# A change to a kernel

A Trainium2 kernel in Tile for eight cores. Each change is traced through the code before it is run; then its result is given, and at the end why.

## The inputs

From the reference program:

~~~python
D_MODEL = 2048
BATCH = 1
SEQ = 256
DEPTH = 1
N_HEADS = 16
HEAD_DIM = D_MODEL // N_HEADS
N_KV_GROUPS = 4
GROUP_SIZE = N_HEADS // N_KV_GROUPS
Q_DIM = N_HEADS * HEAD_DIM
KV_DIM = N_KV_GROUPS * HEAD_DIM
CMP_LEN = 32
CMP_STRIDE = 16
SEL_BLOCK = 64
SEL_TOPN = 16
WINDOW = 512
Q_BLOCK = 64
SSM_CH = D_MODEL
SSM_GROUP = 16
SSM_NGROUPS = SSM_CH // SSM_GROUP
SSM_STATE = 64
DT_MIN = 1e-3
DT_MAX = 1e-1
D_FF = 4 * D_MODEL
EPS = 1e-6
NEG = -1e30
BIG = 1e6
PROJ_WIDTHS = [Q_DIM, KV_DIM, KV_DIM, KV_DIM, KV_DIM, KV_DIM, KV_DIM,
               3 * N_HEADS, SSM_CH, 2 * D_MODEL]
PROJ_COLS = sum(PROJ_WIDTHS)
PROJ_SPLITS = [int(v) for v in np.cumsum(PROJ_WIDTHS)[:-1]]
kernel_name = "hybrid_nsa_s5_gated_block"
~~~

The reference program's inputs, by name, type and shape, before any split over the cores:

~~~text
x: bfloat16 [1, 256, 2048]
c: bfloat16 [1, 2048]
w_ada: bfloat16 [1, 2048, 12288]
b_ada: bfloat16 [1, 12288]
g_mix: bfloat16 [1, 2048]
w_in: bfloat16 [1, 2048, 11312]
w_ck1: bfloat16 [1, 32, 128, 128]
w_ck2: bfloat16 [1, 128, 128]
pe_ck: bfloat16 [1, 32, 128]
w_cv1: bfloat16 [1, 32, 128, 128]
w_cv2: bfloat16 [1, 128, 128]
pe_cv: bfloat16 [1, 32, 128]
a_re: bfloat16 [1, 128, 64]
a_im: bfloat16 [1, 128, 64]
log_dt: bfloat16 [1, 128]
b_re: bfloat16 [1, 128, 64, 16]
b_im: bfloat16 [1, 128, 64, 16]
c_re: bfloat16 [1, 128, 16, 64]
c_im: bfloat16 [1, 128, 16, 64]
d_skip: bfloat16 [1, 2048]
w_glu: bfloat16 [1, 2048, 2048]
b_glu: bfloat16 [1, 2048]
w_out: bfloat16 [1, 2048, 2048]
g_mlp: bfloat16 [1, 2048]
w_up: bfloat16 [1, 2048, 8192]
w_down: bfloat16 [1, 8192, 2048]
g_final: bfloat16 [2048]
~~~

## The kernel

This version passes the check below. Parts that the changes do not touch are left out, as marked.

~~~python
from contextlib import ExitStack
import concourse.bass as bass
import concourse.tile as tile
from concourse import mybir
C8 = ("core_a", "core_b", "hbm")
F32 = mybir.dt.float32
BF = mybir.dt.bfloat16
HF = mybir.dt.float16
ALU = mybir.AluOpType
ACTF = mybir.ActivationFunctionType
AX = mybir.AxisListType
ET = mybir.EngineType
GROUPS = [list(range(8))]
D = 2048
T = 256
EPS = 1e-6
NEG = -1e30
MAGIC = 12582912.0
TWO_PI = 6.283185
INV_2PI = 0.15915494309189535
GELU_C = 0.7978845608028654
def input_shard_spec():
    return {
        "g_mix": (None, C8),
        "g_mlp": (None, C8),
# ... lines 26 to 40 left out
def probe(tc, name, ap):
    pass
def kernel(tc, ins, outs):
    nc = tc.nc
    vpid = nc.vector.partition_id()
    with (
        tc.sbuf_pool(name="wpool", bufs=10) as wp,
        tc.sbuf_pool(name="cpool", bufs=1) as cp,
        tc.psum_pool(name="ps", bufs=4) as pp,
    ):
        with tc.manual_schedule(engines={ET.PE, ET.Activation, ET.DVE, ET.Pool}):
            body(tc, nc, ins, outs, vpid, wp, cp, pp)
def body(tc, nc, ins, outs, vpid, wp, cp, pp):
    V, S, G, PE = nc.vector, nc.scalar, nc.gpsimd, nc.tensor
    def wt(shape, name, dt=BF):
        return wp.tile(shape, dt, name=name, tag="w")
    def ct(shape, name, dt=F32):
        return cp.tile(shape, dt, name=name)
    def qt(shape, name, dt=BF):
        return cp.tile(shape, dt, name=name, tag="c8", bufs=5)
    def st(shape, name, dt=BF):
        return cp.tile(shape, dt, name=name, tag="s5", bufs=7)
    def mt(shape, name, dt=F32):
        return cp.tile(shape, dt, name=name, tag="m", bufs=12)
    def et(shape, name, dt=F32):
        return cp.tile(shape, dt, name=name, tag="e2", bufs=2)
    def ps(shape, name, dt=F32):
        return pp.tile(shape, dt, name=name, tag="ps")
    def px(shape, name, dt=F32):
        return pp.tile(shape, dt, name=name, tag="px")
    def rows(name, cols):
        r = ins[name][:].rearrange("o (k p) n -> p (o k) n", p=128)
        return r[:, :, cols]
    w_in = ins["w_in"][:].rearrange("o (k p) n -> p (o k) n", p=128)
    w_ada = ins["w_ada"][:].rearrange("o (p k) n -> p (o k) n", p=128)
    LIMIT = 3
    big, gate = [], []
    def small(out, in_):
        nc.sync.dma_start(out=out, in_=in_)
    def load(out, in_, **kw):
        d = nc.sync.dma_start(out=out, in_=in_, **kw)
        if len(big) >= LIMIT:
            tc.add_manual_dep(
                d.ins, big[-LIMIT].ins.name,
                mybir.DependencyInfo(mybir.DependencyClass.Sync, mybir.DependencyReason.DATA),
                reason="loads in flight",
            )
        if gate:
            tc.add_manual_dep(
                d.ins, gate.pop().name,
                mybir.DependencyInfo(mybir.DependencyClass.Sync, mybir.DependencyReason.DATA),
                reason="the exchange goes first",
            )
        big.append(d)
        return d
    def halves(t, src):
        load(t[:, 0:8, :], src[:, 0:8, :])
        load(t[:, 8:16, :], src[:, 8:16, :])
# ... lines 99 to 105 left out
    gfin = ct([128, 256], "gfin", BF)
    ada_w = [None] * 6
    def load_ada(j):
        ada_w[j] = wt([128, 16, 256], f"ada_w{j}")
        halves(ada_w[j], w_ada[:, :, bass.ds(pid * 256 + j * D, 256)])
    def load_win(name, off, n=256):
        t = wt([128, 16, n], name)
        halves(t, w_in[:, :, bass.ds(off, n)])
        return t
# ... lines 115 to 126 left out
    small(c_sb[:], ins["c"][:].rearrange("o (p k) -> p (o k)", p=128))
    load_ada(0)
    small(prow[0:6, :], ins["b_ada"][:].rearrange("o (j n) -> (o j) n", j=6)[:, bass.ds(pid * 256, 256)])
    for j, nm in ((6, "g_mix"), (7, "g_mlp"), (8, "b_glu"), (9, "d_skip")):
# ... lines 131 to 136 left out
    cmp_all = ct([128, 8, 16], "cmp_all", HF)
    stack = ExitStack()
    cc = stack.enter_context(
        tc.collective(replica_groups=GROUPS, shared_outs=[ada1_all[:], ys_all[:], kv_all[:], cmp_all[:]], sems=4))
    ident = ct([128, 128], "ident", BF)
    G.memset(ident[:], 1.0)
    G.affine_select(out=ident[:], in_=ident[:], compare_op=ALU.is_equal, fill=0.0, base=0,
                    pattern=[[-1, 128]], channel_multiplier=1)
    identf = ct([128, 128], "identf", F32)
    G.tensor_copy(out=identf[:], in_=ident[:])
    identh = ct([128, 128], "identh", HF)
    G.tensor_copy(out=identh[:], in_=ident[:])
    ones = ct([128, 128], "ones", BF)
    G.memset(ones[:], 1.0)
    onesf = ct([128, 128], "onesf", F32)
    G.memset(onesf[:], 1.0)
    mneg = ct([128, 2, 128], "mneg", BF)
    G.memset(mneg[:], 0.0)
    G.affine_select(out=mneg[:], in_=mneg[:], compare_op=ALU.is_ge, fill=NEG, base=0,
                    pattern=[[0, 2], [-1, 128]], channel_multiplier=1)
    mcmp = ct([128, 2, 15], "mcmp", BF)
    G.memset(mcmp[:], 0.0)
    G.affine_select(out=mcmp[:], in_=mcmp[:], compare_op=ALU.is_ge, fill=NEG, base=-31,
                    pattern=[[128, 2], [-16, 15]], channel_multiplier=1)
    gmask = ct([128, 8], "gmask", F32)
    G.memset(gmask[:], 1.0)
    G.affine_select(out=gmask[:], in_=gmask[:], compare_op=ALU.is_ge, fill=0.0, base=0,
                    pattern=[[-16, 8]], channel_multiplier=1)
    G.affine_select(out=gmask[:], in_=gmask[:], compare_op=ALU.is_ge, fill=0.0, base=15,
                    pattern=[[16, 8]], channel_multiplier=-1)
    sgn = ct([128, 1], "sgn", F32)
    G.memset(sgn[0:64], 1.0)
    G.memset(sgn[64:128], -1.0)
    nidx = ct([128, 49], "nidx", F32)
    G.iota(nidx[:, 0:9], pattern=[[1, 9]], base=0, channel_multiplier=0, allow_small_or_imprecise_dtypes=True)
    G.iota(nidx[:, 9:17], pattern=[[-1, 8]], base=7, channel_multiplier=0, allow_small_or_imprecise_dtypes=True)
    G.iota(nidx[:, 17:49], pattern=[[8, 32]], base=0, channel_multiplier=0, allow_small_or_imprecise_dtypes=True)
    mhalf = ct([128, 2], "mhalf", F32)
    G.memset(mhalf[:], -0.5)
    swp = ct([128, 128], "swp", BF)
    G.tensor_copy(out=swp[:, 0:64], in_=ident[:, 64:128])
    G.tensor_copy(out=swp[:, 64:128], in_=ident[:, 0:64])
    perm = ct([128, 2, 128], "perm", HF)
    for r in range(2):
        for h in range(2):
            G.tensor_copy(out=perm[:, r, 64 * h : 64 * h + 64], in_=identh[:, r : 128 : 2])
    cmp = ct([128, 16], "cmp", HF)
# ... lines 184 to 189 left out
    tr = ps([128, 3, 16], "tr_a", BF)
    PE.transpose(tr[:, 0, :], are_n[:].rearrange("g i p -> g (i p)"), ident[0:16, 0:16])
    PE.transpose(tr[:, 1, :], aim_n[:].rearrange("g i p -> g (i p)"), ident[0:16, 0:16])
    PE.transpose(tr[:, 2, :], ldtb[:], ident[0:16, 0:16])
    A3 = ct([128, 3, 16], "A3", F32)
    V.tensor_copy(A3[:], tr[:])
    are, aim = A3[:, 0, :], A3[:, 1, :]
    dtt = ct([128, 16], "dtt", F32)
    S.activation(dtt[:], A3[:, 2, :], ACTF.Exp)
    for b in range(2):
        S.activation(xn[:, b, :], x_sb[:, b, :], ACTF.Square, accum_out=xss[:, b : b + 1])
    ad = ct([128, 16], "ad", F32)
    V.tensor_mul(ad[:], are, dtt[:])
# ... lines 203 to 206 left out
    rm = ct([128, 16], "rm", F32)
    V.tensor_scalar(out=rm[:], in0=rr[:], scalar1=MAGIC, scalar2=MAGIC, op0=ALU.add, op1=ALU.subtract)
    V.tensor_sub(rr[:], rr[:], rm[:])
    den = ct([128, 16], "den", F32)
# ... lines 211 to 213 left out
    V.tensor_add(den[:], den[:], t1[:])
    V.reciprocal(den[:], den[:])
    ph = qt([128, 2, 16, 49], "ph", F32)
    V.tensor_tensor(out=ph[:, 0], in0=rr[:].unsqueeze(2).to_broadcast([128, 16, 49]),
                    in1=nidx[:].unsqueeze(1).to_broadcast([128, 16, 49]), op=ALU.mult)
    V.tensor_scalar(out=ph[:, 1], in0=ph[:, 0], scalar1=0.25, scalar2=None, op0=ALU.add)
    sc = qt([128, 2, 16, 49], "sc", F32)
    V.tensor_scalar(out=sc[:], in0=ph[:], scalar1=MAGIC, scalar2=MAGIC, op0=ALU.add, op1=ALU.subtract)
    V.tensor_sub(ph[:], ph[:], sc[:])
    LB = st([128, 16, 16, 8], "LB", BF)
# ... lines 224 to 238 left out
    V.scalar_tensor_tensor(out=cond[:], in0=cth[:], scalar=1.0, in1=ch[:], op0=ALU.add, op1=ALU.mult)
# ... lines 240 to 242 left out
    G.tensor_copy(out=LB[:], in_=x1b[:].unsqueeze(3).to_broadcast([128, 16, 16, 8]))
    adn = mt([128, 16, 17], "adn", F32)
    G.tensor_tensor(out=adn[:], in0=ad[:].unsqueeze(2).to_broadcast([128, 16, 17]),
                    in1=nidx[:, 0:17].unsqueeze(1).to_broadcast([128, 16, 17]), op=ALU.mult)
    G.tensor_scalar(out=xvar[:], in0=xss[:], scalar1=1.0 / D, scalar2=EPS, op0=ALU.mult, op1=ALU.add)
    xr = ct([128, 2], "xr", F32)
    G.tensor_tensor(out=xr[:], in0=xvar[:], in1=mhalf[:, 0:2], op=ALU.pow)
    for b in range(2):
        V.tensor_scalar_mul(xn[:, b, :], x_sb[:, b, :], xr[:, b : b + 1])
    def ada_cols(out_ps, o, j):
        for h in range(2):
            for k in range(16):
                PE.matmul(out_ps[:, o + h : o + h + 1], ada_w[j][:, k, h * 128 : (h + 1) * 128],
                          cond[:, k : k + 1], start=(k == 0), stop=(k == 15))
# ... lines 257 to 259 left out
    def x_transposes(q):
        tps = px([128, 4, T], "tps", HF)
        for kk in range(4):
            k = 4 * q + kk
            for b in range(2):
                PE.transpose(tps[:, kk, b * 128 : (b + 1) * 128], xn[:, b, k * 128 : (k + 1) * 128], identh[:])
        xTp.append(tps)
# ... lines 267 to 271 left out
    bada = [cols[:, j, :] for j in range(6)]
# ... lines 273 to 276 left out
    V.scalar_tensor_tensor(out=ada1[:, 2:4], in0=ada1[:, 2:4], scalar=1.0, in1=gmix_c, op0=ALU.add, op1=ALU.mult)
# ... lines 278 to 284 left out
    G.tensor_copy(out=E1[:], in_=Yb[:, 0].unsqueeze(3).to_broadcast([128, 16, 16, 9]))
# ... lines 286 to 288 left out
    S.activation(B2[:], x2_ps[:].unsqueeze(3).to_broadcast([128, 16, 16, 8]), ACTF.Copy)
    inc = cc.remote_dma_broadcast_einops(ada1_all[:], ada1[:], remote_sem=cc.sems[0], repeat="R p f -> S p R f")
    first_send = [i for i in nc.cur_bb.bb.instructions if i.engine == mybir.EngineType.Pool][-1]
    cc.wait_inc(cc.sems[0], inc, acquire=[ada1_all[:]])
    gate.append(first_send)
    G.tensor_copy(out=Y2[:], in_=Yb[:, 1].unsqueeze(3).to_broadcast([128, 16, 16, 9]))
    cosT = mt([128, 16, 32], "cosT", F32)
    sinT = mt([128, 16, 32], "sinT", F32)
    G.tensor_copy(out=cosT[:], in_=sc[:, 1, :, 17:49])
    G.tensor_scalar(out=sinT[:], in0=sc[:, 0, :, 17:49], scalar1=sgn[:, 0:1], scalar2=None, op0=ALU.mult)
    dec = mt([128, 16, 32], "dec", F32)
    G.tensor_copy(out=dec[:], in_=mag[:, :, 8:9].to_broadcast([128, 16, 32]))
# ... lines 301 to 310 left out
    def load_compressor(lo):
        n1, n2, n3 = ("w_ck1", "w_ck2", "pe_ck") if lo else ("w_cv1", "w_cv2", "pe_cv")
        cnd = (pid < 4) if lo else (pid >= 4)
        src = ins[n1][0].rearrange("(h l) (d r) e -> h d l (r e)", h=2, r=2)
        for h in range(2):
            nc.sync.dma_start(out=c1w[64 * h : 64 * h + 64].rearrange("p l r e -> p l (r e)"), in_=src[h], cond=cnd)
        nc.sync.dma_start(out=c2w[:], in_=ins[n2][0], cond=cnd)
        nc.sync.dma_start(out=pe_n[:], in_=ins[n3][0].rearrange("(h l) d -> l h d", h=2), cond=cnd)
    load_compressor(True)
    w_q = load_win("w_q", pid * 256)
    w_gt = ct([128, 16, 6], "w_gt", BF)
# ... lines 322 to 325 left out
    w_glu = wt([128, 16, 256], "w_glu")
    halves(w_glu, rows("w_glu", slice(0, 256)))
    load_ada(2)
    load_ada(3)
    load_ada(4)
    w_out = wt([128, 16, 256], "w_out")
    halves(w_out, rows("w_out", slice(0, 256)))
    w_up = [wt([128, 16, 256], f"w_up{j}") for j in range(2)]
    def load_up(j, i):
        load(w_up[j][:, 8 * i : 8 * i + 8, :], rows("w_up", slice(j * 256, (j + 1) * 256))[:, 8 * i : 8 * i + 8, :])
    for j in range(2):
        load_up(j, 0)
        load_up(j, 1)
    w_dn = []
    wdv = ins["w_down"][:].rearrange("o (k p) n -> p (o k) n", p=128)
    def load_dn(j):
        t = wt([128, 2, D], f"w_dn{j}")
        for i in range(2):
            load(t[:, i, :], wdv[:, 2 * j + i, :])
        w_dn.append(t)
    def last_send():
        gate.append([i for i in nc.cur_bb.bb.instructions if i.engine == ET.Pool][-1])
    lre = mt([128, 16, 17], "lre", F32)
    lim = mt([128, 16, 17], "lim", F32)
    em1 = ct([128, 16], "em1", F32)
    V.scalar_tensor_tensor(out=em1[:], in0=mag[:, :, 1], scalar=1.0, in1=thalf[:], op0=ALU.add, op1=ALU.mult)
    V.tensor_mul(lre[:], mag[:], sc[:, 1, :, 0:17])
    V.tensor_mul(lim[:], mag[:], sc[:, 0, :, 0:17])
    nr = ct([128, 16], "nr", F32)
    V.tensor_mul(nr[:], em1[:], sc[:, 1, :, 1])
    V.scalar_tensor_tensor(out=nr[:], in0=sc[:, 1, :, 1], scalar=-1.0, in1=nr[:], op0=ALU.add, op1=ALU.add)
    cre = ct([128, 16], "cre", F32)
    ncim = ct([128, 16], "ncim", F32)
# ... lines 359 to 368 left out
    for k in range(16):
        r, h, q = k // 2, k % 2, k // 4
        a1s, sh1s = ada1_all[:, r, 2 + h : 3 + h], ada1_all[:, r, h : h + 1]
        if q in (0, 2):
            V.tensor_scalar(out=uT[:, k, :], in0=xTp[q][:, k % 4, :], scalar1=a1s, scalar2=sh1s, op0=ALU.mult, op1=ALU.add)
        else:
            S.activation(uT[:, k, :], xTp[q][:, k % 4, :], ACTF.Identity, bias=sh1s, scale=a1s)
    u1 = mt([128, 4, 16, 8], "u1", F32)
    mur = ct([128, 16, 8], "mur", BF)
# ... lines 378 to 391 left out
    def bc(a, n):
        return a[:].unsqueeze(2).to_broadcast([128, 16, 16, n])
    warm = ct([128, 16], "warm", F32)
# ... lines 395 to 398 left out
    for h in range(2):
        V.tensor_scalar_mul(dskd[:, h, :], ident[:], dskip_c[:, h : h + 1])
    def proj(p, w, h, ts_=slice(0, T)):
        for n, k in enumerate((0, 4, 1, 5, 2, 6, 3, 7, 8, 12, 9, 13, 10, 14, 11, 15)):
            PE.matmul(p, w[:, k, h * 128 : (h + 1) * 128], uT[:, k, ts_], start=(n == 0), stop=(n == 15))
# ... lines 404 to 420 left out
    LBT = qt([128, 16, 128], "LBT", BF)
# ... lines 422 to 425 left out
    U = mt([128, 2, 4, 2, 32], "U", BF)
# ... lines 427 to 435 left out
    inc = cc.remote_dma_broadcast_einops(kv_all[:].rearrange("p a g t -> p (a g t)").rearrange("p (r f) -> p r f", r=8),
                                         kv[:].rearrange("p i t -> p (i t)"), remote_sem=cc.sems[1], repeat="R p f -> S p R f")
    cc.wait_inc(cc.sems[1], inc, acquire=[kv_all[:]])
    S_ps = px([128, 16, 32], "S_ps")
    Q_ps = px([128, 16, 32], "Q_ps")
# ... lines 441 to 451 left out
    BD = st([128, 2, 8, 128], "BD", BF)
# ... lines 453 to 492 left out
    KX = mt([128, 2, 240], "KX", HF)
# ... lines 494 to 514 left out
    YI = mt([128, 2, 8, 32], "YI", F32)
# ... lines 516 to 519 left out
    def gelu_in(a, y):
        V.scalar_tensor_tensor(out=a, in0=y, scalar=0.044715, in1=y, op0=ALU.mult, op1=ALU.mult)
        V.scalar_tensor_tensor(out=a, in0=a, scalar=1.0, in1=y, op0=ALU.add, op1=ALU.mult)
# ... lines 523 to 528 left out
    V.tensor_scalar(out=hid[:], in0=hid_ps[:, 0:15], scalar1=hb[:, 0:1], scalar2=None, op0=ALU.add)
# ... lines 530 to 534 left out
        V.scalar_tensor_tensor(out=ys2[:, h].rearrange("p k s -> p s k"), in0=ga_[:, h], scalar=1.0, in1=yy[:, h], op0=ALU.add, op1=ALU.mult)
    inc = cc.remote_dma_broadcast_einops(ys_all[:].rearrange("p r h t -> p r (h t)"), ys2[:].rearrange("p h k s -> p (h k s)"),
                                         remote_sem=cc.sems[3], repeat="R p f -> S p R f")
    cc.wait_inc(cc.sems[3], inc, acquire=[ys_all[:]])
    hidg = ct([128, 15], "hidg", HF)
    V.scalar_tensor_tensor(out=hidg[:], in0=hia[:], scalar=1.0, in1=hid[:], op0=ALU.add, op1=ALU.mult)
# ... lines 541 to 546 left out
    inc = cc.remote_dma_broadcast_einops(cmp_all[:], cmp[:], remote_sem=cc.sems[2], repeat="R p f -> S p R f")
    cc.wait_inc(cc.sems[2], inc, acquire=[cmp_all[:]])
    stack.close()
    proj(q_ps[:, 1], w_q, 1)
    S.copy(qT[:], q_ps[:])
    gts = ct([128, 2, 6], "gts", F32)
    g_ps = ps([128, 2, 6], "gt_ps")
    for b in range(2):
        for k in range(16):
            PE.matmul(g_ps[:, b, :], uT[:, k, b * 128 : (b + 1) * 128], w_gt[:, k, :], start=(k == 0), stop=(k == 15))
    S.activation(gts[:], g_ps[:], ACTF.Tanh, scale=0.5)
    vg = vpid // 2
    kT = ct([128, 2, T], "kT", HF)
# ... lines 560 to 562 left out
    V.tensor_copy(vT[:], kva[:, :, 1, bass.ds(vg, 1), :].rearrange("p i o t -> p i (o t)"))
    V.tensor_scalar(out=gts[:], in0=gts[:], scalar1=0.5, scalar2=0.5, op0=ALU.mult, op1=ALU.add)
    v_ps = ps([128, 2, 2, 128], "v_ps", HF)
    for b in range(2):
        for i in range(2):
            PE.transpose(v_ps[:, b, i, :], vT[:, i, b * 128 : (b + 1) * 128], identh[:])
    v_sb = ct([128, 2, 256], "v_sb", BF)
    S.copy(v_sb[:], v_ps[:].rearrange("p b i d -> p b (i d)"))
    scale = 128.0 ** -0.5
    PT = st([128, 2, 2, 3, 128], "PT", BF)
    PTc = ct([15, 2, T], "PTc", BF)
# ... lines 574 to 578 left out
    for b in range(2):
        for hd in range(2):
            n = 128 * (b + 1)
            s_ps = px([128, 2, n], "s_ps")
            s_pss[b, hd] = s_ps
            for i in range(2):
                PE.matmul(s_ps[:, i, :], qT[:, hd, b * 128 : (b + 1) * 128], kT[:, i, 0:n], start=True, stop=False)
                PE.matmul(s_ps[:, i, n - 128 : n], ident[:], mneg[:, i, :], start=False, stop=True)
            V.tensor_reduce(out=mx[:, b, hd, 1:3], in_=s_ps[:], axis=AX.X, op=ALU.max)
        V.tensor_scalar(out=nb[:, b, :, 1:3], in0=mx[:, b, :, 1:3], scalar1=-scale, scalar2=1e20, op0=ALU.mult, op1=ALU.min)
    z2 = ct([128, 2, 2, 128], "z2", BF)
    z_all = qt([128, 2, 8, 256], "z_all")
    hA0 = st([128, 8, 2, 129], "hA0")
    hA1 = st([128, 8, 2, 128], "hA1")
    ss_all = [ct([128, 8], f"ss_all{b}", F32) for b in range(2)]
    rcvs = [st([128, 8, 256], f"rcv{b}") for b in range(2)]
    fins = [st([128, 8, 258], f"fin{b}") for b in range(2)]
    dsts = [z_all[:, 0], z_all[:, 1], hA0[:], hA1[:], ss_all[0][:], ss_all[1][:], rcvs[0][:], rcvs[1][:], fins[0][:], fins[1][:]]
    cc = stack.enter_context(tc.collective(replica_groups=GROUPS, shared_outs=dsts, sems=10))
    halves_ = [slice(0, 128), slice(128, 256)]
    bgh = ct([128, 2], "bgh", F32)
    V.tensor_scalar_mul(bgh[:], bglu_c, 0.5)
    tha = ct([128, 2, T], "tha", BF)
    thb = ct([128, 2, T], "thb", BF)
    m1 = et([128, 2, T], "m1", F32)
    m3 = et([128, 2, T], "m3", F32)
    prs, prcs = {}, {}
    def gate_proj(w, b, dst):
        p = ps([128, 2, 128], "gate_ps")
        for h in range(2):
            proj(p[:, h], w, h, halves_[b])
        return lambda: S.activation(dst[:, :, halves_[b]], p[:], ACTF.Tanh, scale=0.5)
    def exps(b, hd):
        n = 128 * (b + 1)
        pr = cp.tile([128, 2, n], BF, name=f"pr{b}{hd}", tag=f"pr{b}{hd}")
        prs[b, hd] = pr
        for i in range(2):
            S.activation(pr[:, i, :], s_pss[b, hd][:, i, :], ACTF.Exp, bias=nb[:, b, hd, 1 + i : 2 + i], scale=scale,
                         accum_out=sm[:, b, hd, 1 + i : 2 + i])
    def expc(b, hd):
        prc = cp.tile([128, 15], BF, name="prc", tag="prc", bufs=4)
        prcs[b, hd] = prc
        S.activation(prc[:], cs_ps[:, b, hd, 0:15], ACTF.Exp, bias=nb[:, b, hd, 0:1], scale=scale,
                     accum_out=sm[:, b, hd, 0:1])
    def weigh(b):
        V.tensor_scalar_max(sm[:, b], sm[:, b], 1e-30)
        V.reciprocal(cf[:, b], sm[:, b])
        V.tensor_mul(cf[:, b], cf[:, b], gts[:, b, :].rearrange("p (h i) -> p h i", h=2))
        for hd in range(2):
            pr, prc = prs[b, hd], prcs[b, hd]
            for i in range(2):
                V.tensor_scalar_mul(pr[:, i, :], pr[:, i, :], cf[:, b, hd, 1 + i : 2 + i])
            V.tensor_scalar_mul(prc[:], prc[:], cf[:, b, hd, 0:1])
    def transpose_weights(b):
        for hd in range(2):
            pr, prc = prs[b, hd], prcs[b, hd]
            pt_ps = px([128, 5, 128], "pt_ps", BF)
            for i in range(2):
                for kb in range(b + 1):
                    PE.transpose(pt_ps[:, i * (b + 1) + kb, :], pr[:, i, kb * 128 : (kb + 1) * 128], ident[:])
            PE.transpose(pt_ps[0:15, 4, :], prc[:], ident[:])
            S.copy(PT[:, hd, :, b : 2 * b + 1, :],
                   pt_ps[:, 0 : 2 * (b + 1), :].rearrange("p (i k) t -> p i k t", i=2))
            V.tensor_copy(PTc[:, hd, b * 128 : (b + 1) * 128], pt_ps[0:15, 4, :])
    def glu(b):
        ts_ = halves_[b]
        V.scalar_tensor_tensor(out=m1[:, :, ts_], in0=thb[:, :, ts_], scalar=1.0,
                               in1=ys2[:].rearrange("p h k s -> p h (k s)")[:, :, ts_], op0=ALU.add, op1=ALU.mult)
        thg = mt([128, 2, 128], "thg", F32)
        for i in range(2):
            p = ps([128, 128], "glu_ps")
            for k in range(16):
                PE.matmul(p[:], w_glu[:, k, i * 128 : (i + 1) * 128], ys_all[:, k // 2, k % 2, ts_],
                          start=(k == 0), stop=(k == 15))
            S.activation(thg[:, i, :], p[:], ACTF.Tanh, bias=bgh[:, i : i + 1], scale=0.25)
        V.scalar_tensor_tensor(out=thg[:], in0=thg[:], scalar=1.0, in1=m1[:, :, ts_], op0=ALU.add, op1=ALU.mult)
        return thg
    def merge(b, thg):
        ts_ = halves_[b]
        o_ps = px([128, 2, 128], "o_ps")
        for hd in range(2):
            for i in range(2):
                for kb in range(b + 1):
                    PE.matmul(o_ps[:, hd, :], v_sb[:, kb, i * 128 : (i + 1) * 128], PT[:, hd, i, b + kb, :],
                              start=(i == 0 and kb == 0), stop=False)
            PE.matmul(o_ps[:, hd, :], vc[:], PTc[:, hd, ts_], start=False, stop=True)
        V.scalar_tensor_tensor(out=m3[:, :, ts_], in0=tha[:, :, ts_], scalar=1.0, in1=o_ps[:], op0=ALU.add, op1=ALU.mult)
        V.scalar_tensor_tensor(out=z2[:, b], in0=thg[:], scalar=0.25, in1=m3[:, :, ts_], op0=ALU.mult, op1=ALU.add)
        inc = cc.remote_dma_broadcast_einops(z_all[:, b], z2[:, b].rearrange("p h t -> p (h t)"),
                                             remote_sem=cc.sems[b], repeat="R p f -> S p R f")
        if b == 1:
            last_send()
        cc.wait_inc(cc.sems[b], inc, acquire=[z_all[:, b]])
    exps(0, 0)
    exps(0, 1)
    tanh_a = gate_proj(w_ga, 0, tha)
    exps(1, 0)
    exps(1, 1)
    kvcT = ct([128, 2, 16], "kvcT", HF)
    V.tensor_copy(kvcT[:], cmp_all[:].rearrange("p (i g) n -> p i g n", i=2)[:, :, bass.ds(vg, 1), :].rearrange("p i o n -> p i (o n)"))
    kcT = kvcT[:, 0, 0:15]
# ... lines 680 to 684 left out
    for b in range(2):
        for hd in range(2):
            PE.matmul(cs_ps[:, b, hd, 0:15], qT[:, hd, b * 128 : (b + 1) * 128], kcT, start=True, stop=False)
            PE.matmul(cs_ps[:, b, hd, 0:15], ident[:], mcmp[:, b, :], start=False, stop=True)
    V.tensor_reduce(out=mx[:, :, :, 0], in_=cs_ps[:, :, :, 0:15], axis=AX.X, op=ALU.max)
    V.tensor_scalar(out=nb[:, :, :, 0], in0=mx[:, :, :, 0], scalar1=-scale, scalar2=1e20, op0=ALU.mult, op1=ALU.min)
    for b in range(2):
        for hd in range(2):
# ... lines 693 to 699 left out
    merge(0, thg0)
    ada2_ps = px([128, 8], "ada2_ps")
    gt1h = ct([128, 2], "gt1h", F32)
    ada2 = ct([128, 8], "ada2", F32)
    a2 = ct([128, 2], "a2", F32)
    tanh_a = gate_proj(w_ga, 1, tha)
    tanh_a()
    ada_cols(ada2_ps, 0, 2)
    tanh_b = gate_proj(w_gb, 1, thb)
    tanh_b()
    ada_cols(ada2_ps, 2, 3)
    weigh(1)
    transpose_weights(1)
    ada_cols(ada2_ps, 4, 4)
    thg1 = glu(1)
    merge(1, thg1)
    for j in (2, 3):
        w_up.append(wt([128, 16, 256], f"w_up{j}"))
    load_up(2, 0)
    hT = et([128, 2, 2, 128], "hT", F32)
    hA = [ct([128, 2, 129], "hA_a", BF), ct([128, 2, 128], "hA_b", BF)]
    ss = ct([128, 2], "ss", F32)
    rb = ct([128, 2, 128], "rb", F32)
    V.tensor_add(ada2[:, 0:6], ada2_ps[:, 0:6], cols[:, 2:5, :].rearrange("p j h -> p (j h)"))
    V.tensor_scalar_mul(gt1h[:], ada2[:, 0:2], 0.5)
    V.scalar_tensor_tensor(out=a2[:], in0=ada2[:, 4:6], scalar=1.0, in1=gmlp_c, op0=ALU.add, op1=ALU.mult)
    V.tensor_copy(hA[0][:, :, 128], ada2[:, 2:4])
    xoT = ct([128, 2, T], "xoT", BF)
    xo_ps = px([128, 2, T], "xo_ps", BF)
    for h in range(2):
        for b in range(2):
            PE.transpose(xo_ps[:, h, b * 128 : (b + 1) * 128], x_own[:, b, h * 128 : (h + 1) * 128], ident[:])
    S.copy(xoT[:], xo_ps[:])
    hsq = [mt([128, 2, 128], f"hsq{b}", BF) for b in range(2)]
    ops = {}
    def project(b, i):
        ops[b, i] = (px if i else ps)([128, 128], "out_ps")
        for k in range(16):
            PE.matmul(ops[b, i][:], w_out[:, k, i * 128 : (i + 1) * 128],
                      z_all[:, b, k // 2, (k % 2) * 128 : (k % 2) * 128 + 128], start=(k == 0), stop=(k == 15))
        V.scalar_tensor_tensor(out=hT[:, b, i, :], in0=ops[b, i][:], scalar=gt1h[:, i : i + 1],
                               in1=xoT[:, i, b * 128 : (b + 1) * 128], op0=ALU.mult, op1=ALU.add)
        V.tensor_scalar_mul(hA[b][:, i, 0:128], hT[:, b, i, :], a2[:, i : i + 1])
    def send_h(b):
        S.activation(hsq[b][:], hT[:, b], ACTF.Square)
        dst = (hA0 if b == 0 else hA1)[:].rearrange("p r h t -> p r (h t)")
        src = hA[b][:].rearrange("p h t -> p (h t)")
        inc = cc.remote_dma_broadcast_einops(dst, src, remote_sem=cc.sems[2 + b], repeat="R p f -> S p R f")
        cc.wait_inc(cc.sems[2 + b], inc, acquire=[(hA0 if b == 0 else hA1)[:]])
    def send_squares(b):
        ss_ps = ps([128, 1], "ss_ps")
        for i in range(2):
            PE.matmul(ss_ps[:], hsq[b][:, i, :], ones[:, 0:1], start=(i == 0), stop=(i == 1))
        V.tensor_copy(ss[:, b : b + 1], ss_ps[:])
        inc = cc.remote_dma_broadcast_einops(ss_all[b][:].unsqueeze(2), ss[:, b : b + 1], remote_sem=cc.sems[4 + b],
                                             repeat="R p f -> S p R f")
        last_send()
        cc.wait_inc(cc.sems[4 + b], inc, acquire=[ss_all[b][:]])
    project(0, 0)
    project(0, 1)
    send_h(0)
    project(1, 0)
    send_squares(0)
    load_up(2, 1)
    project(1, 1)
    send_h(1)
    send_squares(1)
    for i in range(2):
        load_up(3, i)
    for j in range(3):
        load_dn(j)
    load_ada(5)
    load_dn(3)
    small(gfin[:], ins["g_final"][:].unsqueeze(0).to_broadcast([128, 256]))
    hr_ps = ps([128, 2, 256], "hr_ps")
    for b in range(2):
        for h in range(2):
            PE.transpose(hr_ps[:, b, h * 128 : (h + 1) * 128], hT[:, b, h, :], identf[:])
    hr = et([128, 2, 256], "hr", F32)
    S.copy(hr[:], hr_ps[:])
    def make_rb(b):
        rt = ct([128, 2], f"rt{b}", F32)
        V.tensor_reduce(out=rt[:, 0:1], in_=ss_all[b][:], axis=AX.X, op=ALU.add)
        V.tensor_scalar(out=rt[:, 0:1], in0=rt[:, 0:1], scalar1=1.0 / D, scalar2=EPS, op0=ALU.mult, op1=ALU.add)
        G.tensor_tensor(out=rt[:, 1:2], in0=rt[:, 0:1], in1=mhalf[:, 0:1], op=ALU.pow)
        dgr = mt([128, 128], "dgr", F32)
        V.tensor_scalar_mul(dgr[:], identf[:], rt[:, 1:2])
        rb_ps = ps([128, 128], "rb_ps")
        PE.matmul(rb_ps[:], onesf[:], dgr[:], start=True, stop=True)
        V.tensor_copy(rb[:, b, :], rb_ps[:])
    ub = ct([128, 8], "ub", F32)
    fT = st([128, 2, 8, 128], "fT", BF)
    def evac_up(b, f, p):
        if b == 0:
            V.tensor_copy(ub[:, f : f + 1], p[:, 128:129])
        ft = mt([128, 128], "ft", F32)
        V.tensor_mul(ft[:], p[:, 0:128], rb[:, b, :])
        fr = mt([128, 128], "fr", BF)
        S.activation(fr[:], ft[:], ACTF.Relu, bias=ub[:, f : f + 1])
        V.tensor_mul(fT[:, b, f, :], fr[:], fr[:])
    for b in range(2):
        n = 129 if b == 0 else 128
        hx = hA0 if b == 0 else hA1
        held = []
        for f in range(8):
            p = (ps if f % 2 else px)([128, n], "up_ps")
            for k in range(16):
                PE.matmul(p[:], w_up[f // 2][:, k, (f % 2) * 128 : (f % 2) * 128 + 128], hx[:, k // 2, k % 2, :],
                          start=(k == 0), stop=(k == 15))
            held.append((f, p))
            if f == (2 if b == 0 else 1):
                make_rb(b)
            if f >= (2 if b == 0 else 1):
                for g, q in held:
                    evac_up(b, g, q)
                held = []
    dn = {}
    def down(b, j, n):
        if j == 0:
            dn[b, n] = (px if b else ps)([128, 512], "dn_ps")
        for k in range(2):
            PE.matmul(dn[b, n][:], fT[:, b, 2 * j + k, :], w_dn[j][:, k, n * 512 : (n + 1) * 512],
                      start=(j == 0 and k == 0), stop=(j == 3 and k == 1))
    snds = [st([128, 8, 256], f"snd{b}") for b in range(2)]
    def evac_dn(b, n):
        o = snds[b][:, 2 * n : 2 * n + 2, :].rearrange("p a c -> p (a c)")
        if n % 2 == 0:
            V.tensor_copy(o, dn[b, n][:])
        else:
            S.copy(o, dn[b, n][:])
    def send_dn(b):
        inc = cc.remote_dma_broadcast_einops(rcvs[b][:], snds[b][:], remote_sem=cc.sems[6 + b], rearrange="R p S f -> S p R f")
        cc.wait_inc(cc.sems[6 + b], inc, acquire=[rcvs[b][:]])
    for b, j in ((0, 0), (0, 1), (1, 0), (0, 2)):
        for n in range(4):
            down(b, j, n)
    for n in range(4):
        down(1, 1, n)
    for n in range(4):
        down(0, 3, n)
        evac_dn(0, n)
    send_dn(0)
    gt2b = ct([128, 256], "gt2b", F32)
    for n in range(4):
        down(1, 2, n)
        down(1, 3, n)
        evac_dn(1, n)
        if n == 0:
            ada3_ps = ps([128, 2], "ada3_ps")
            ada_cols(ada3_ps, 0, 5)
            V.tensor_add(ada2[:, 6:8], ada3_ps[:], bada[5])
            dg = mt([128, 2, 128], "dg", F32)
            for h in range(2):
                V.tensor_scalar_mul(dg[:, h, :], identf[:], ada2[:, 6 + h : 7 + h])
        if n == 1:
            gt2_ps = ps([128, 256], "gt2_ps")
            for h in range(2):
                PE.matmul(gt2_ps[:, h * 128 : (h + 1) * 128], onesf[:], dg[:, h, :], start=True, stop=True)
            S.copy(gt2b[:], gt2_ps[:])
    send_dn(1)
    if True:
        for b in range(2):
            rd = ps([128, 256], "rd")
            for r in range(8):
                PE.matmul(rd[:], ident[:], rcvs[b][:, r, :], start=(r == 0), stop=(r == 7))
            h2 = mt([128, 256], f"h2{b}", F32)
            V.tensor_mul(h2[:], rd[:], gt2b[:])
            V.tensor_add(h2[:], h2[:], hr[:, b, :])
            hg = mt([128, 258], f"hg{b}", BF)
            V.tensor_mul(hg[:, 0:256], h2[:], gfin[:])
            hs = mt([128, 256], f"hs{b}", BF)
            hss = ct([128, 1], f"hss{b}", F32)
            S.activation(hs[:], h2[:], ACTF.Square, accum_out=hss[:])
            V.tensor_copy(hg[:, 256:257], hss[:])
            V.tensor_sub(hg[:, 257:258], hss[:], hg[:, 256:257])
            inc = cc.remote_dma_broadcast_einops(fins[b][:], hg[:], remote_sem=cc.sems[8 + b], repeat="R p f -> S p R f")
            cc.wait_inc(cc.sems[8 + b], inc, acquire=[fins[b][:]])
    stack.close()
    for b in range(2):
        fin = fins[b]
        sf = ct([128, 1], f"sf{b}", F32)
        V.tensor_reduce(out=sf[:], in_=fin[:, :, 256:258], axis=AX.XY, op=ALU.add)
        V.tensor_scalar(out=sf[:], in0=sf[:], scalar1=1.0 / D, scalar2=EPS, op0=ALU.mult, op1=ALU.add)
        G.tensor_tensor(out=sf[:], in0=sf[:], in1=mhalf[:, 0:1], op=ALU.pow)
        ob = st([128, 8, 256], f"ob{b}")
        V.tensor_scalar_mul(ob[:], fin[:, :, 0:256], sf[:, 0:1])
        nc.sync.dma_start(out=outs[0][0, b * 128 : (b + 1) * 128, :].rearrange("p (r c) -> p r c", r=8), in_=ob[:])
~~~

## The check

Each version is built for the chip and then run in the instruction-level simulator with its race detector on. The run must end, and the outputs must be finite and agree with the reference within bounds. A version can fail by a data race, a semaphore race, a deadlock, NaN or inf, wrong values, a read of memory that it has not written, or a refusal by the build. The simulator fills memory that was never written with NaN and refuses most reads of bytes that still belong to an earlier tile. Tile gives a tile its slot at its first write; tiles of one tag take their slots in the order in which the code first writes them, while other ready work may be reordered; a deadlock over slots is found when the kernel is built.

## Change 1, to the kernel above

~~~diff
--- before.py
+++ after.py
@@ -48,7 +48,7 @@
         tc.sbuf_pool(name="cpool", bufs=1) as cp,
         tc.psum_pool(name="ps", bufs=4) as pp,
     ):
-        with tc.manual_schedule(engines={ET.PE, ET.Activation, ET.DVE, ET.Pool}):
+        with tc.manual_schedule(engines={ET.PE, ET.Activation, ET.DVE, ET.Pool, ET.SP}):
             body(tc, nc, ins, outs, vpid, wp, cp, pp)
 def body(tc, nc, ins, outs, vpid, wp, cp, pp):
     V, S, G, PE = nc.vector, nc.scalar, nc.gpsimd, nc.tensor
@@ -171,6 +171,8 @@
     G.iota(nidx[:, 0:9], pattern=[[1, 9]], base=0, channel_multiplier=0, allow_small_or_imprecise_dtypes=True)
     G.iota(nidx[:, 9:17], pattern=[[-1, 8]], base=7, channel_multiplier=0, allow_small_or_imprecise_dtypes=True)
     G.iota(nidx[:, 17:49], pattern=[[8, 32]], base=0, channel_multiplier=0, allow_small_or_imprecise_dtypes=True)
+    epst = ct([128, 1], "epst", F32)
+    G.memset(epst[:], EPS)
     mhalf = ct([128, 2], "mhalf", F32)
     G.memset(mhalf[:], -0.5)
     swp = ct([128, 128], "swp", BF)
@@ -333,9 +335,9 @@
     w_up = [wt([128, 16, 256], f"w_up{j}") for j in range(2)]
     def load_up(j, i):
         load(w_up[j][:, 8 * i : 8 * i + 8, :], rows("w_up", slice(j * 256, (j + 1) * 256))[:, 8 * i : 8 * i + 8, :])
-    for j in range(2):
-        load_up(j, 0)
-        load_up(j, 1)
+    load_up(0, 0)
+    load_up(0, 1)
+    load_ada(5)
     w_dn = []
     wdv = ins["w_down"][:].rearrange("o (k p) n -> p (o k) n", p=128)
     def load_dn(j):
@@ -592,9 +594,9 @@
     hA1 = st([128, 8, 2, 128], "hA1")
     ss_all = [ct([128, 8], f"ss_all{b}", F32) for b in range(2)]
     rcvs = [st([128, 8, 256], f"rcv{b}") for b in range(2)]
-    fins = [st([128, 8, 258], f"fin{b}") for b in range(2)]
+    fins = [st([128, 8, 260], f"fin{b}") for b in range(2)]
     dsts = [z_all[:, 0], z_all[:, 1], hA0[:], hA1[:], ss_all[0][:], ss_all[1][:], rcvs[0][:], rcvs[1][:], fins[0][:], fins[1][:]]
-    cc = stack.enter_context(tc.collective(replica_groups=GROUPS, shared_outs=dsts, sems=10))
+    cc = stack.enter_context(tc.collective(replica_groups=GROUPS, shared_outs=dsts, sems=12))
     halves_ = [slice(0, 128), slice(128, 256)]
     bgh = ct([128, 2], "bgh", F32)
     V.tensor_scalar_mul(bgh[:], bglu_c, 0.5)
@@ -666,8 +668,6 @@
         V.scalar_tensor_tensor(out=z2[:, b], in0=thg[:], scalar=0.25, in1=m3[:, :, ts_], op0=ALU.mult, op1=ALU.add)
         inc = cc.remote_dma_broadcast_einops(z_all[:, b], z2[:, b].rearrange("p h t -> p (h t)"),
                                              remote_sem=cc.sems[b], repeat="R p f -> S p R f")
-        if b == 1:
-            last_send()
         cc.wait_inc(cc.sems[b], inc, acquire=[z_all[:, b]])
     exps(0, 0)
     exps(0, 1)
@@ -711,11 +711,11 @@
     weigh(1)
     transpose_weights(1)
     ada_cols(ada2_ps, 4, 4)
+    load_up(1, 0)
     thg1 = glu(1)
     merge(1, thg1)
     for j in (2, 3):
         w_up.append(wt([128, 16, 256], f"w_up{j}"))
-    load_up(2, 0)
     hT = et([128, 2, 2, 128], "hT", F32)
     hA = [ct([128, 2, 129], "hA_a", BF), ct([128, 2, 128], "hA_b", BF)]
     ss = ct([128, 2], "ss", F32)
@@ -745,6 +745,7 @@
         dst = (hA0 if b == 0 else hA1)[:].rearrange("p r h t -> p r (h t)")
         src = hA[b][:].rearrange("p h t -> p (h t)")
         inc = cc.remote_dma_broadcast_einops(dst, src, remote_sem=cc.sems[2 + b], repeat="R p f -> S p R f")
+        last_send()
         cc.wait_inc(cc.sems[2 + b], inc, acquire=[(hA0 if b == 0 else hA1)[:]])
     def send_squares(b):
         ss_ps = ps([128, 1], "ss_ps")
@@ -753,30 +754,39 @@
         V.tensor_copy(ss[:, b : b + 1], ss_ps[:])
         inc = cc.remote_dma_broadcast_einops(ss_all[b][:].unsqueeze(2), ss[:, b : b + 1], remote_sem=cc.sems[4 + b],
                                              repeat="R p f -> S p R f")
-        last_send()
         cc.wait_inc(cc.sems[4 + b], inc, acquire=[ss_all[b][:]])
     project(0, 0)
     project(0, 1)
     send_h(0)
+    load_up(1, 1)
     project(1, 0)
     send_squares(0)
-    load_up(2, 1)
     project(1, 1)
     send_h(1)
-    send_squares(1)
-    for i in range(2):
-        load_up(3, i)
-    for j in range(3):
+    for j in (2, 3):
+        for i in range(2):
+            load_up(j, i)
+    for j in range(4):
         load_dn(j)
-    load_ada(5)
-    load_dn(3)
+    ada3_ps = ps([128, 2], "ada3_ps")
+    ada_cols(ada3_ps, 0, 5)
+    V.tensor_add(ada2[:, 6:8], ada3_ps[:], bada[5])
+    dg = mt([128, 2, 128], "dg", F32)
+    for h in range(2):
+        V.tensor_scalar_mul(dg[:, h, :], identf[:], ada2[:, 6 + h : 7 + h])
     small(gfin[:], ins["g_final"][:].unsqueeze(0).to_broadcast([128, 256]))
-    hr_ps = ps([128, 2, 256], "hr_ps")
-    for b in range(2):
+    hr = et([128, 2, 256], "hr", F32)
+    gt2b = ct([128, 256], "gt2b", F32)
+    def rows_and_gt2():
+        hr_ps = ps([128, 2, 256], "hr_ps")
+        for b in range(2):
+            for h in range(2):
+                PE.transpose(hr_ps[:, b, h * 128 : (h + 1) * 128], hT[:, b, h, :], identf[:])
+        S.copy(hr[:], hr_ps[:])
+        gt2_ps = ps([128, 256], "gt2_ps")
         for h in range(2):
-            PE.transpose(hr_ps[:, b, h * 128 : (h + 1) * 128], hT[:, b, h, :], identf[:])
-    hr = et([128, 2, 256], "hr", F32)
-    S.copy(hr[:], hr_ps[:])
+            PE.matmul(gt2_ps[:, h * 128 : (h + 1) * 128], onesf[:], dg[:, h, :], start=True, stop=True)
+        S.copy(gt2b[:], gt2_ps[:])
     def make_rb(b):
         rt = ct([128, 2], f"rt{b}", F32)
         V.tensor_reduce(out=rt[:, 0:1], in_=ss_all[b][:], axis=AX.X, op=ALU.add)
@@ -789,6 +799,7 @@
         V.tensor_copy(rb[:, b, :], rb_ps[:])
     ub = ct([128, 8], "ub", F32)
     fT = st([128, 2, 8, 128], "fT", BF)
+    late = []
     def evac_up(b, f, p):
         if b == 0:
             V.tensor_copy(ub[:, f : f + 1], p[:, 128:129])
@@ -796,91 +807,129 @@
         V.tensor_mul(ft[:], p[:, 0:128], rb[:, b, :])
         fr = mt([128, 128], "fr", BF)
         S.activation(fr[:], ft[:], ACTF.Relu, bias=ub[:, f : f + 1])
-        V.tensor_mul(fT[:, b, f, :], fr[:], fr[:])
-    for b in range(2):
+        square_up()
+        late.append((fT[:, b, f, :], fr[:]))
+    def square_up():
+        while late:
+            o, r = late.pop()
+            V.tensor_mul(o, r, r)
+    held = []
+    for b, f0 in ((0, 0), (1, 0), (0, 4), (1, 4)):
         n = 129 if b == 0 else 128
         hx = hA0 if b == 0 else hA1
-        held = []
-        for f in range(8):
+        for f in range(f0, f0 + 4):
             p = (ps if f % 2 else px)([128, n], "up_ps")
             for k in range(16):
                 PE.matmul(p[:], w_up[f // 2][:, k, (f % 2) * 128 : (f % 2) * 128 + 128], hx[:, k // 2, k % 2, :],
                           start=(k == 0), stop=(k == 15))
-            held.append((f, p))
-            if f == (2 if b == 0 else 1):
+            held.append((b, f, p))
+            if (b, f) == (0, 0):
+                send_squares(1)
+                rows_and_gt2()
+            if f == 1:
                 make_rb(b)
-            if f >= (2 if b == 0 else 1):
-                for g, q in held:
-                    evac_up(b, g, q)
+            if f >= 1:
+                for h in held:
+                    evac_up(*h)
                 held = []
+    square_up()
     dn = {}
-    def down(b, j, n):
-        if j == 0:
-            dn[b, n] = (px if b else ps)([128, 512], "dn_ps")
-        for k in range(2):
-            PE.matmul(dn[b, n][:], fT[:, b, 2 * j + k, :], w_dn[j][:, k, n * 512 : (n + 1) * 512],
-                      start=(j == 0 and k == 0), stop=(j == 3 and k == 1))
+    def down(b, n, js):
+        if (b, n) == (1, 3):
+            for q in range(2):
+                dn[b, q + 3] = (px if q else ps)([128, 4, 64], "dn_ps")
+                for j in range(8):
+                    PE.matmul(dn[b, q + 3][:], fT[:, b, j, :],
+                              w_dn[j // 2][:, j % 2, :].rearrange("p (r c) -> p r c", r=8)[:, 4 * q : 4 * q + 4, 192:256],
+                              start=(j == 0), stop=(j == 7))
+            return
+        if js[0] == 0:
+            dn[b, n] = (px if b else ps)([128, 8, 64], "dn_ps")
+        for j in js:
+            for k in range(2):
+                PE.matmul(dn[b, n][:], fT[:, b, 2 * j + k, :],
+                          w_dn[j][:, k, :].rearrange("p (r c) -> p r c", r=8)[:, :, 64 * n : 64 * n + 64],
+                          start=(j == 0 and k == 0), stop=(j == 3 and k == 1))
     snds = [st([128, 8, 256], f"snd{b}") for b in range(2)]
     def evac_dn(b, n):
-        o = snds[b][:, 2 * n : 2 * n + 2, :].rearrange("p a c -> p (a c)")
+        if (b, n) == (1, 3):
+            S.copy(snds[b][:, 0:4, 192:256], dn[b, 3][:])
+            V.tensor_copy(snds[b][:, 4:8, 192:256], dn[b, 4][:])
+            return
+        o = snds[b][:, :, 64 * n : 64 * n + 64]
         if n % 2 == 0:
             V.tensor_copy(o, dn[b, n][:])
         else:
             S.copy(o, dn[b, n][:])
-    def send_dn(b):
-        inc = cc.remote_dma_broadcast_einops(rcvs[b][:], snds[b][:], remote_sem=cc.sems[6 + b], rearrange="R p S f -> S p R f")
-        cc.wait_inc(cc.sems[6 + b], inc, acquire=[rcvs[b][:]])
-    for b, j in ((0, 0), (0, 1), (1, 0), (0, 2)):
+    def send_dn(b, cs, sem):
+        inc = cc.remote_dma_broadcast_einops(rcvs[b][:, :, cs], snds[b][:, :, cs], remote_sem=cc.sems[sem],
+                                             rearrange="R p S f -> S p R f")
+        cc.wait_inc(cc.sems[sem], inc, acquire=[rcvs[b][:, :, cs]])
+    h2 = mt([128, 2, 256], "h2", F32)
+    hg = [mt([128, 260], f"hg{b}", BF) for b in range(2)]
+    V.memset(hg[0][:, 258:260], 0.0)
+    hs = mt([128, 256], "hs", BF)
+    def reduce_dn(b, cs, part):
+        n = cs.stop - cs.start
+        rd = ps([128, n], "rd")
+        for r in range(8):
+            PE.matmul(rd[:], ident[:], rcvs[b][:, r, cs], start=(r == 0), stop=(r == 7))
+        h = h2[:, b, cs]
+        V.tensor_mul(h, rd[:], gt2b[:, cs])
+        V.tensor_add(h, h, hr[:, b, cs])
+        S.activation(hs[:, cs], h, ACTF.Square, accum_out=hg[b][:, 256 + 2 * part : 258 + 2 * part].bitcast(F32))
+        V.tensor_mul(hg[b][:, cs], h, gfin[:, cs])
+    def send_fin(b, cs, sem):
+        inc = cc.remote_dma_broadcast_einops(fins[b][:, :, cs], hg[b][:, cs], remote_sem=cc.sems[sem], repeat="R p f -> S p R f")
+        cc.wait_inc(cc.sems[sem], inc, acquire=[fins[b][:, :, cs]])
+    obs = [st([128, 8, 256], f"ob{b}") for b in range(2)]
+    sfs = [ct([128, 1], f"sf{b}", F32) for b in range(2)]
+    def rms(b):
+        sf = sfs[b]
+        V.tensor_reduce(out=sf[:], in_=fins[b][:, :, 256:260].bitcast(F32), axis=AX.XY, op=ALU.add)
+        if b == 0:
+            V.tensor_scalar(out=sf[:], in0=sf[:], scalar1=1.0 / D, scalar2=EPS, op0=ALU.mult, op1=ALU.add)
+            G.tensor_tensor(out=sf[:], in0=sf[:], in1=mhalf[:, 0:1], op=ALU.pow)
+        else:
+            S.activation(sf[:], sf[:], ACTF.Sqrt, bias=epst[:, 0:1], scale=1.0 / D)
+            V.reciprocal(sf[:], sf[:])
+    def store(b):
+        fin, sf = fins[b], sfs[b]
+        o = outs[0][0, b * 128 : (b + 1) * 128, :].rearrange("p (r c) -> p r c", r=8)
+        for i, (r0, r1) in enumerate(((0, 3), (6, 8), (3, 6))):
+            ob = obs[b][:, r0:r1, :]
+            if i == 1:
+                S.activation(ob, fin[:, r0:r1, 0:256], ACTF.Copy, scale=sf[:, 0:1])
+            else:
+                V.tensor_scalar_mul(ob, fin[:, r0:r1, 0:256], sf[:, 0:1])
+            nc.sync.dma_start(out=o[:, r0:r1, :], in_=ob)
+    whole = slice(0, 256)
+    for j in range(3):
         for n in range(4):
-            down(b, j, n)
+            down(0, n, [j])
     for n in range(4):
-        down(1, 1, n)
+        down(0, n, [3])
+        evac_dn(0, n)
+    send_dn(0, whole, 6)
     for n in range(4):
-        down(0, 3, n)
-        evac_dn(0, n)
-    send_dn(0)
-    gt2b = ct([128, 256], "gt2b", F32)
-    for n in range(4):
-        down(1, 2, n)
-        down(1, 3, n)
+        if n == 1:
+            down(1, n, [0, 1])
+            reduce_dn(0, whole, 0)
+            send_fin(0, slice(0, 260), 8)
+            down(1, n, [2, 3])
+        else:
+            down(1, n, [0, 1, 2, 3])
         evac_dn(1, n)
-        if n == 0:
-            ada3_ps = ps([128, 2], "ada3_ps")
-            ada_cols(ada3_ps, 0, 5)
-            V.tensor_add(ada2[:, 6:8], ada3_ps[:], bada[5])
-            dg = mt([128, 2, 128], "dg", F32)
-            for h in range(2):
-                V.tensor_scalar_mul(dg[:, h, :], identf[:], ada2[:, 6 + h : 7 + h])
-        if n == 1:
-            gt2_ps = ps([128, 256], "gt2_ps")
-            for h in range(2):
-                PE.matmul(gt2_ps[:, h * 128 : (h + 1) * 128], onesf[:], dg[:, h, :], start=True, stop=True)
-            S.copy(gt2b[:], gt2_ps[:])
-    send_dn(1)
-    if True:
-        for b in range(2):
-            rd = ps([128, 256], "rd")
-            for r in range(8):
-                PE.matmul(rd[:], ident[:], rcvs[b][:, r, :], start=(r == 0), stop=(r == 7))
-            h2 = mt([128, 256], f"h2{b}", F32)
-            V.tensor_mul(h2[:], rd[:], gt2b[:])
-            V.tensor_add(h2[:], h2[:], hr[:, b, :])
-            hg = mt([128, 258], f"hg{b}", BF)
-            V.tensor_mul(hg[:, 0:256], h2[:], gfin[:])
-            hs = mt([128, 256], f"hs{b}", BF)
-            hss = ct([128, 1], f"hss{b}", F32)
-            S.activation(hs[:], h2[:], ACTF.Square, accum_out=hss[:])
-            V.tensor_copy(hg[:, 256:257], hss[:])
-            V.tensor_sub(hg[:, 257:258], hss[:], hg[:, 256:257])
-            inc = cc.remote_dma_broadcast_einops(fins[b][:], hg[:], remote_sem=cc.sems[8 + b], repeat="R p f -> S p R f")
-            cc.wait_inc(cc.sems[8 + b], inc, acquire=[fins[b][:]])
+        if n == 2:
+            send_dn(1, slice(0, 192), 7)
+    send_dn(1, slice(192, 256), 10)
+    reduce_dn(1, slice(0, 192), 0)
+    send_fin(1, slice(0, 192), 9)
+    rms(0)
+    reduce_dn(1, slice(192, 256), 1)
+    send_fin(1, slice(192, 260), 11)
+    S.activation(warm[:, 0:1], epst[:, 0:1], ACTF.Sqrt)
+    store(0)
     stack.close()
-    for b in range(2):
-        fin = fins[b]
-        sf = ct([128, 1], f"sf{b}", F32)
-        V.tensor_reduce(out=sf[:], in_=fin[:, :, 256:258], axis=AX.XY, op=ALU.add)
-        V.tensor_scalar(out=sf[:], in0=sf[:], scalar1=1.0 / D, scalar2=EPS, op0=ALU.mult, op1=ALU.add)
-        G.tensor_tensor(out=sf[:], in0=sf[:], in1=mhalf[:, 0:1], op=ALU.pow)
-        ob = st([128, 8, 256], f"ob{b}")
-        V.tensor_scalar_mul(ob[:], fin[:, :, 0:256], sf[:, 0:1])
-        nc.sync.dma_start(out=outs[0][0, b * 128 : (b + 1) * 128, :].rearrange("p (r c) -> p r c", r=8), in_=ob[:])
+    rms(1)
+    store(1)
~~~

### Trace

1. Hunks in order.
- `manual_schedule` gains `ET.SP`; `nc.sync` DMAs follow code order.
- New `epst` [128,1] F32, memset by Pool.
- Early loads become up0 (two halves) and `load_ada(5)`, tag "w".
- `fins` widen 258 to 260, tag "s5"; second collective `sems=12`.
- The `last_send()` calls move to `send_h`; `load_up(1,0)`, `load_up(1,1)` move later.
- `ada3`, `dg` move before the up loop; `hr`, `gt2b` go into `rows_and_gt2`.
- The up loop is split in quarters; squares are deferred through `late`.
- `down`, `evac_dn` use 64-column slices per rank; (1,3) uses two PSUM tiles.
- `send_dn`, `reduce_dn`, `send_fin` work on column parts; `rms` and `store` replace the tail.

2. SP order and "w" slots (10). Can an in-order SP wait on a slot that only later loads would free? The lines 115 to 126 and 322 to 325 are partly left out. `load_ada(5)` and up0 replace up0 and up1, so the number of tiles first written there is unchanged. `load_up(1,0)` stands after `proj(q_ps[:, 1], w_q, 1)`, the last read of `w_q`. Up2, up3 and dn0 to dn3 need six slots after `send_h(1)`; by then `w_ga`, `w_gb`, `w_glu`, ada2, ada3, ada4 and `w_out` have had their last reads in code order: seven. None depends on a later SP load, and ada5's release is not needed.

3. Gates. `send_h(0)` appends its last Pool instruction, popped by `load_up(1,1)`; `send_h(1)` appends one, popped by `load_up(2,0)`. Each send needs `w_out`, loaded earlier on SP. up1's second half is issued before up's f=2 matmul in code. No cycle.

4. The moved `ada3`. `ada_cols(ada3_ps, 0, 5)` reads ada5, loaded early, and `cond`. `dg` reads `ada2[:, 6:8]`, written the line before. `rows_and_gt2` runs at (0,0) after `project(1,1)`, so all four `hT` quarters exist. `hr` takes tag "e2" (2 slots): m1, m3, hT, hr; m3 is last read in `merge(1)`. Closed.

5. Up loop. First trip b=0, f=0: px tile held, then `send_squares(1)` (ps), `hr_ps` (ps, 2048 B), `gt2_ps` (ps). f=1: ps tile, `make_rb(0)`, both evacuated. Then b=1: f=0 held, f=1 calls `make_rb(1)` after the squares were sent and awaited. At (0,4) `f >= 1` evacuates at once. `ub[f]` is written by b=0 before b=1 for each f. Peak ps use is below 4.

6. Deferred squares. Each `evac_up` squares the previous `fr`, then appends its own; the final `square_up()` precedes every `down`. At most two `fr` live among 12 "m" slots. All 16 `fT` blocks are written.

7. `down` mapping. Column r·256 + 64n + c lands in `snds[:, r, 64n + c]`, matching the old rank layout. [128,8,64] F32 is 2048 B, one bank, within the PSUM limit the Trainium skill states on its PSUM page. For b=0 four ps tiles accumulate, each in its own bank. For b=1: n=0, 1, 2 in px; n=3 makes `dn[1,3]` (ps) and `dn[1,4]` (px). At n=1, `rd` takes a ps slot, and `evac_dn(0, n)` has freed those. Start is at j=0,k=0 and stop at j=3,k=1; the special case covers j=0..7. The interposed `rd` group sits in another bank, so it cannot clear has_written bits of `dn[1,1]`.

8. Semaphores. Indices: z 0,1; h 2,3; squares 4,5; dn0 6; dn1 7 and 10; fin0 8; fin1 9 and 11. All distinct, maximum 11 under 12. Can a core block on a receive whose send stands behind a blocked instruction elsewhere? All cores run one order and each wait follows its own send, so the earliest unmet wait always has its senders ready.

9. Partial transfers. `send_dn(1, 0:192)` follows the n=2 evacuation; the n=3 evacuation writes columns 192:256, disjoint from the bytes in flight. `reduce_dn(1, 0:192)` reads rcv columns under sem 7; the other part lands in disjoint bytes under sem 10. `send_fin(1, 0:192)` reads `hg[1]` columns written just before; later writes touch 192:260 only. Closed by the slices.

10. Sum words. `hg[:, 256:258].bitcast(F32)` is byte 512, part 1 byte 516, both multiples of 4. For b=0 `V.memset(hg[0][:, 258:260], 0.0)` fills the second; for b=1 both parts write. `fins[:, :, 256:260].bitcast(F32)` is [128,8,2], row step 520 B = 130 words, reduced over XY: sixteen words per row. Does a bf16 copy alter fp32 bits? Source and destination share a dtype, so no cast occurs. A low half could look like a bf16 NaN, but no arithmetic reads it as bf16: `store` reads only 0:256. Whether a check examines a copy's view is not stated.

11. "s5" slots (7). PT, hA0, hA1, rcv0, rcv1, fin0, fin1 fill them; `fT` follows PT, `snd0` and `snd1` follow hA0 and hA1. `ob0` is now written before `stack.close()`: `fT` ended with `down(1,3)`, in code order earlier, so one slot is free. `ob1` is written after the close, with the rcv and snd tiles finished. A fin row set grows 4128 to 4160 B; growth is small.

12. Tail operands. `Sqrt` with a [128,1] bias and immediate scale, and `Copy` with a per-partition scale pointer, are forms the Trainium skill's ScalarE page allows (scale and bias may be [128,1] operands). `rms(1)` computes sqrt(sum/D + EPS), then the reciprocal: the same value as pow -0.5. `epst` is memset early. `warm` is declared before and only overwritten. `store` ranges (0,3), (6,8), (3,6) cover eight ranks; its DMAs follow the writers of `ob`.

13. Weighing. No fault was followed to a failure. The riskiest new access is the fp32 sum carried in bf16 columns through split transfers, closed by `V.memset(hg[0][:, 258:260], 0.0)` and the separate semaphores 9 and 11. Left open are the builder's view of sliced `acquire` regions and hidden loads under the ordered SP queue. The forecast is a pass.

Verdict before the run: it passes the check (chance of passing: 73 in 100).

### Result

The version produced NaN or inf.

~~~text
concourse.bass_interp.WorkerFailure: Worker process crashed during simulation: 2 (exit code 1), 7 (exit code 1)
Worker 2 raised bass_rust.NonfiniteError: hg0_2036 has 1 nan elements, 0.0030048076923076925%
(The other workers' errors are in this exception's `raised`, and on stderr.)
~~~

## Trying a fix

The message names `hg0`, the BF tile [128, 260]: 1 of 33280 elements is 0.0030048 percent. `S.activation(hs[:, cs], h, ACTF.Square, accum_out=...bitcast(F32))` stores an fp32 sum over two bf16 columns, which `send_fin` passes on as bf16. The sum's low half holds mantissa bits; all ones in its exponent place with a nonzero rest reads as NaN. A NaN in `h` would also have marked a data column, so the one element is likely such a half. Step 10 named the pattern and let it pass. The change dropped the split into a rounded bf16 sum and its remainder. A repair can send finite bf16 words; restoring that split for each part fills the same four columns. `rms` must drop its `bitcast(F32)` too, the only other printed view of this kind.

~~~diff
--- before.py
+++ after.py
@@ -870,4 +870,5 @@
     V.memset(hg[0][:, 258:260], 0.0)
     hs = mt([128, 256], "hs", BF)
+    hss = ct([128, 4], "hss", F32)
     def reduce_dn(b, cs, part):
         n = cs.stop - cs.start
@@ -878,6 +879,9 @@
         V.tensor_mul(h, rd[:], gt2b[:, cs])
         V.tensor_add(h, h, hr[:, b, cs])
-        S.activation(hs[:, cs], h, ACTF.Square, accum_out=hg[b][:, 256 + 2 * part : 258 + 2 * part].bitcast(F32))
+        i, o = 2 * b + part, 256 + 2 * part
+        S.activation(hs[:, cs], h, ACTF.Square, accum_out=hss[:, i : i + 1])
         V.tensor_mul(hg[b][:, cs], h, gfin[:, cs])
+        V.tensor_copy(hg[b][:, o : o + 1], hss[:, i : i + 1])
+        V.tensor_sub(hg[b][:, o + 1 : o + 2], hss[:, i : i + 1], hg[b][:, o : o + 1])
     def send_fin(b, cs, sem):
         inc = cc.remote_dma_broadcast_einops(fins[b][:, :, cs], hg[b][:, cs], remote_sem=cc.sems[sem], repeat="R p f -> S p R f")
@@ -887,5 +891,5 @@
     def rms(b):
         sf = sfs[b]
-        V.tensor_reduce(out=sf[:], in_=fins[b][:, :, 256:260].bitcast(F32), axis=AX.XY, op=ALU.add)
+        V.tensor_reduce(out=sf[:], in_=fins[b][:, :, 256:260], axis=AX.XY, op=ALU.add)
         if b == 0:
             V.tensor_scalar(out=sf[:], in0=sf[:], scalar1=1.0 / D, scalar2=EPS, op0=ALU.mult, op1=ALU.add)
~~~

Both words of each part are now bf16 numbers made by arithmetic, so no raw mantissa half is sent. For b=0 the memset keeps the last two columns zero, and `rms` adds 32 finite words a row. The split is the one in the passing kernel, so its rounding is known to suffice. `hss` takes 16 bytes a partition, padded to 32, less than the two dropped `hss` tiles padded alike. A race or deadlock in the split tail, hidden behind the crash, is the main risk; a pass is likelier. Chance of passing: 84 in 100.

The patched version passed the check.

The pass bears out that the raw float32 sum in bf16 columns tripped the check; which access raised the error stays unshown. The patched version was not run on a chip. The patch removes the bit patterns that the checker refused, though a chip would have carried them unharmed: what is sent is now a rounded sum and its remainder, with the column split kept. It gives up the exact float32 sum and adds two Vector instructions for each of three parts. The printed code shows no further place to mend.

## Why change 1 failed

The deciding rule is a finiteness check in the dtype through which the bytes are seen; it comes from the message, not from arithmetic on the values. A random low half is NaN as bf16 for 254 of 65536 patterns, about 0.5 expected over a core's 128 partitions. Before the change `V.tensor_copy` and `V.tensor_sub` wrote two ordinary bf16 values.

Only the checker objects. A chip would carry the bits unchanged, since same-dtype copies do not cast, and `rms` reads the sum as F32.

The trace in hindsight. Step 10 met the pattern and let it go: "no arithmetic reads it as bf16". It then left open "Whether a check examines a copy's view". The stated check fails a version for NaN or inf and does not limit that to arithmetic, so a value seen by a copy was within reach. The printed code supplied the rest: `send_fin` reads `hg[b][:, cs]` without a bitcast over columns 0:260. The odds for one sum on one core, taken over eight cores and the three sums that each sends, make at least one hit very probable.

Step 13 named this access the riskiest but closed it with the memset of `258:260` and separate semaphores, neither of which changes the bits of the sum in columns 256:258. The patched version keeps both and changes only how the sum is stored and read.

Step 8 also spoke of cores blocking at each wait; `cc.wait_inc` by default executes nothing itself and holds later users of the acquired buffers. Its conclusion is unaffected.

To carry over. When a change packs float32 words into a bf16 tile through a bitcast, check every later access through the bf16 view, plain copies and sends included, because the low half can be a NaN or inf pattern and the message shows this checker judging such bytes as bf16.
